# A change to a kernel

A Trainium2 kernel in Tile for eight cores. Each change is traced through the code before it is run; then its result is given, and at the end why.

## The inputs

From the reference program:

~~~python
D_MODEL = 1024
BATCH = 1
SEQ = 1024
DEPTH = 1
FOX_HEAD_DIM = 64
FOX_HEADS = (D_MODEL // 2) // FOX_HEAD_DIM
FOX_WIDTH = FOX_HEADS * FOX_HEAD_DIM
RET_HEAD_DIM = 128
RET_HEADS = (D_MODEL - FOX_WIDTH) // RET_HEAD_DIM
RET_WIDTH = RET_HEADS * RET_HEAD_DIM
MIX_WIDTH = FOX_WIDTH + RET_WIDTH
D_FF = 256 * int(math.ceil(8 * D_MODEL / 3 / 256))
CONV_WIDTH = 3
Q_BLOCK = 128
RET_CHUNK = 128
ROPE_BASE = 10000.0
LN_EPS = 1e-5
GN_EPS = 1e-6
ALPHA = (2 * DEPTH) ** 0.25
BETA = (8 * DEPTH) ** -0.25
IN_SIZES = [FOX_WIDTH, FOX_WIDTH, FOX_WIDTH, FOX_HEADS,
            RET_WIDTH, RET_WIDTH, RET_WIDTH, RET_WIDTH]
IN_COLS = sum(IN_SIZES)
IN_SPLITS = [int(v) for v in np.cumsum(IN_SIZES)[:-1]]
kernel_name = "fox_retnet_hymba_deepnorm_adaln_layer"
_drawn_inputs = setup_float32
def setup_float32(seed: int = 0) -> dict:
    key = jax.random.key(0)
    ks = jax.random.split(key, 16)
    f32 = jnp.float32
    x = jax.random.normal(ks[0], (BATCH, SEQ, D_MODEL), f32)
    c = jax.random.normal(ks[1], (BATCH, D_MODEL), f32)
    w_ada = jax.random.normal(ks[2], (DEPTH, D_MODEL, 6 * D_MODEL), f32) * D_MODEL ** -0.5
    b_ada = 0.01 * jax.random.normal(ks[3], (DEPTH, 6 * D_MODEL), f32)
    col_scale = np.ones((IN_COLS,), np.float32)
    fv0 = 2 * FOX_WIDTH
    col_scale[fv0:fv0 + FOX_WIDTH] = BETA
    rv0 = 3 * FOX_WIDTH + FOX_HEADS + 2 * RET_WIDTH
    col_scale[rv0:rv0 + RET_WIDTH] = BETA
    w_in = (jax.random.normal(ks[4], (DEPTH, D_MODEL, IN_COLS), f32)
            * D_MODEL ** -0.5 * jnp.asarray(col_scale))
    b_f = 2.0 + 0.1 * jax.random.normal(ks[5], (DEPTH, FOX_HEADS), f32)
    w_out = jax.random.normal(ks[6], (DEPTH, MIX_WIDTH, D_MODEL), f32) * MIX_WIDTH ** -0.5 * BETA
    ln1_g = 1.0 + 0.02 * jax.random.normal(ks[7], (DEPTH, D_MODEL), f32)
    ln1_b = 0.02 * jax.random.normal(ks[8], (DEPTH, D_MODEL), f32)
    w_up = jax.random.normal(ks[9], (DEPTH, D_MODEL, 2 * D_FF), f32) * D_MODEL ** -0.5 * BETA
    conv_w = jax.random.normal(ks[10], (DEPTH, CONV_WIDTH, 2 * D_FF), f32) * CONV_WIDTH ** -0.5
    conv_b = 0.02 * jax.random.normal(ks[11], (DEPTH, 2 * D_FF), f32)
    w_down = jax.random.normal(ks[12], (DEPTH, D_FF, D_MODEL), f32) * D_FF ** -0.5 * BETA
    ln2_g = 1.0 + 0.02 * jax.random.normal(ks[13], (DEPTH, D_MODEL), f32)
    ln2_b = 0.02 * jax.random.normal(ks[14], (DEPTH, D_MODEL), f32)
    return {"x": x, "c": c, "w_ada": w_ada, "b_ada": b_ada, "w_in": w_in,
            "b_f": b_f, "w_out": w_out, "ln1_g": ln1_g, "ln1_b": ln1_b,
            "w_up": w_up, "conv_w": conv_w, "conv_b": conv_b, "w_down": w_down,
            "ln2_g": ln2_g, "ln2_b": ln2_b}
def setup_float32(seed=0):
    import zlib
    import numpy as np
    out = dict(_drawn_inputs(seed))
    spreads = {}
    factors = {'b_ada': 8.0,
     'b_f': 64.0,
     'ln1_g': 7.872,
     'ln1_b': 8.283,
     'conv_b': 8.0,
     'ln2_g': 7.517,
     'ln2_b': 7.871}
    for name, (base, spread) in spreads.items():
        noise = np.random.default_rng([zlib.crc32(name.encode()), seed]).standard_normal(out[name].shape)
        drawn = base * np.exp(spread * noise) if base else spread * noise
        out[name] = __import__('jax').numpy.asarray(drawn.astype(out[name].dtype))
    for name, factor in factors.items():
        out[name] = (out[name] * factor).astype(out[name].dtype)
    return out
def setup_inputs():
    return {k: jnp.asarray(v).astype(jnp.bfloat16) for k, v in setup_float32(0).items()}
~~~

## The kernel

This version passes the check below.

~~~python
import math
import numpy as np
import ml_dtypes
import concourse.bass as bass
from concourse import mybir
from concourse.kernels.custom_comms.mesh import tile_mesh_alltoall_device
from concourse.kernels.custom_comms.operand import get_peer_info
from concourse.libnrt import ArmIdentity
P = 128
BF = mybir.dt.bfloat16
F32 = mybir.dt.float32
ACTF = mybir.ActivationFunctionType
ALU = mybir.AluOpType
AX = mybir.AxisListType
GROUPS = [list(range(8))]
ALPHA = 2.0 ** 0.25
D = 1024
DFF = 2816
NT = 22
GATE = 9
WARM0 = 8
WARM1 = 6
WARM2 = 6
WARM3 = 6
def input_shard_spec():
    return {}
def _const_tables():
    bf = ml_dtypes.bfloat16
    p = np.arange(P)
    ident = np.eye(P, dtype=np.float32)
    causal_kq = (p[:, None] <= p[None, :]).astype(np.float32)
    neg_qk = np.where(p[None, :] > p[:, None], -1e30, 0.0).astype(np.float32)
    neg_kq = np.where(p[:, None] > p[None, :], -1e30, 0.0).astype(np.float32)
    cb = np.concatenate([ident, causal_kq, neg_qk, neg_kq], axis=1).astype(bf)
    pos = np.arange(1024, dtype=np.float64)
    inv = 10000.0 ** (-np.arange(0, 128, 2, dtype=np.float64) / 128)
    ang = pos[:, None] * inv[None, :]
    c, s = np.cos(ang), np.sin(ang)
    tabs = []
    for h in range(4):
        lg = np.log1p(-np.exp2(-5.0 - h))
        gq = np.exp(pos * lg)[:, None]
        gk = np.exp(-pos * lg)[:, None] * 128.0 ** -0.5
        t = np.stack([c * gq, c * gk, s * gq, s * gk], axis=1)
        t = t.reshape(8, P, 4, 64).transpose(1, 0, 2, 3)
        tabs.append(t)
    tabs = np.stack(tabs, axis=0)
    tabs = tabs.reshape(4, P, 2, 4 * 4 * 64).transpose(0, 2, 1, 3).reshape(8 * P, 4 * 4 * 64).astype(bf)
    flag = np.ones((8, P, 4), np.float32)
    flag[0, :, 0] = 0.0
    flag[0::2, :, 1] = 0.0
    flag[1::2, :, 2] = 0.0
    return cb, tabs, flag.reshape(8 * P, 4)
def kernel(tc, ins, outs):
    nc = tc.nc
    cb_np, tabs_np, flag_np = _const_tables()
    cb_d = nc.inline_tensor(cb_np, name="cb_d")
    tabs_d = nc.inline_tensor(tabs_np, name="tabs_d")
    flag_d = nc.inline_tensor(flag_np, name="flag_d")
    x_d = ins["x"][0]
    win = ins["w_in"][0].rearrange("(k p) n -> p k n", p=P)
    wada = ins["w_ada"][0].rearrange("(p k) n -> p k n", k=8)
    wout_d = ins["w_out"][0]
    wup_d = ins["w_up"][0].rearrange("(k p) n -> p k n", p=P)
    wdn_d = ins["w_down"][0].rearrange("(t p) n -> p t n", p=P)
    out_d = outs[0][0]
    sp = nc.sync
    g = nc.gpsimd
    v = nc.vector
    act = nc.scalar
    pe = nc.tensor
    perm = tc.alloc_tile_pool(name="perm", bufs=1)
    pB = tc.alloc_tile_pool(name="pB", bufs=1)
    psB = tc.alloc_tile_pool(name="psB", bufs=1, space=bass.MemoryType.PSUM)
    def small(shape, name, dt=F32, pool=None):
        return (pool or pB).tile(shape, dt, name=name)
    def ps(shape, dt=F32):
        return psB.tile(shape, dt, name="g", tag="g", bufs=6)
    def sync_dep(a, b):
        tc.add_manual_dep(a.ins, b.ins.name,
                          mybir.DependencyInfo(mybir.DependencyClass.Sync, mybir.DependencyReason.DATA),
                          reason="order")
    def order_dep(a, b):
        tc.add_manual_dep(a.ins, b.ins.name,
                          mybir.DependencyInfo(mybir.DependencyClass.NoSync, mybir.DependencyReason.DATA),
                          reason="order")
    act.preload_act_table_set("natural_log_exp_and_others")
    vA = pB.tile([48, P], BF, name="vA")
    g.dma_start(out=vA[:], in_=ins["b_ada"][0].rearrange("(a b) -> a b", b=P))
    bfall = pB.tile([P, 8], BF, name="bfall")
    g.dma_start(out=bfall[:], in_=ins["b_f"][0:1, :].partition_broadcast(P))
    cT = pB.tile([P, 8], BF, name="cT")
    sp.dma_start(out=cT[:], in_=ins["c"][0].rearrange("(p k) -> p k", k=8))
    cb = perm.tile([P, 4, P], BF, name="cb")
    xv = x_d.rearrange("(b p) d -> p b d", p=P)
    xt = pB.tile([P, 8, D], BF, name="xt")
    for b in range(2):
        sp.dma_start(out=xt[:, b, :], in_=xv[:, b, :])
    pid = nc.sync.partition_id()
    head = pid // 2
    pid_pe = nc.tensor.partition_id()
    pid_a = nc.scalar.partition_id()
    pid_v = nc.vector.partition_id()
    warm = perm.tile([P, 512], BF, name="warm")
    g.memset(warm[:], 0.0)
    def warmup(pool, n, tag="g", bufs=6):
        t_ = pool.tile([P, 512], F32, name="wm", tag=tag, bufs=bufs)
        for _ in range(n):
            pe.matmul(t_[:], lhsT=warm[:, 0:128], rhs=warm[:], start=True, stop=True)
    wa1 = pB.tile([P, 8, 256], BF, name="wa1", tag="wa1")
    sp.dma_start(out=wa1[:], in_=wada[:, :, bass.ds(pid * 256, 256)])
    sp.dma_start(out=cb[:], in_=cb_d[:].rearrange("p (a b) -> p a b", a=4))
    ident, caus, negqk, negkq = (cb[:, i, :] for i in range(4))
    chain = []
    DEPTH = 3
    EARLY = 3
    def pre(out, in_, depth=DEPTH, **kw):
        i = sp.dma_start(out=out, in_=in_, **kw)
        if len(chain) >= depth:
            sync_dep(i, chain[-depth])
        chain.append(i)
        return i
    flag = perm.tile([P, 4], F32, name="flag")
    sp.dma_start(out=flag[:], in_=flag_d[bass.ds(pid * 128, 128), :])
    for b in range(2, 4):
        pre(xt[:, b, :], xv[:, b, :], depth=EARLY)
    wqk = pB.tile([P, 8, 128], BF, name="wqk")
    pre(wqk[:, :, 0:64], win[:, :, bass.ds(pid * 64, 64)], depth=EARLY)
    pre(wqk[:, :, 64:128], win[:, :, bass.ds(512 + pid * 64, 64)], depth=EARLY)
    wrA = pB.tile([P, 8, 65], BF, name="wrA")
    pre(wrA[:, :, 0:64], win[:, :, bass.ds(1024 + pid * 64, 64)], depth=EARLY)
    pre(wrA[:, :, 64:65], win[:, :, bass.ds(1536 + pid, 1)], allow_slow_non_contiguous=True)
    for b in range(4, 8):
        pre(xt[:, b, :], xv[:, b, :])
    wrB = pB.tile([P, 8, 512], BF, name="wrB")
    for j, c0 in enumerate((2056, 2568, 1544, 3080)):
        pre(wrB[:, :, 128 * j:128 * j + 128], win[:, :, bass.ds(c0 + head * 128, 128)])
    tabs = pB.tile([P, 4, 4, 64], BF, name="tabs")
    pre(tabs[:], tabs_d[bass.ds(pid * 128, 128), :].rearrange("p (b f e) -> p b f e", b=4, f=4))
    wa2 = pB.tile([P, 8, 512], BF, name="wa2")
    pre(wa2[:, 0:4, :], wada[:, 0:4, bass.ds(2048 + pid * 512, 512)])
    pre(wa2[:, 4:8, :], wada[:, 4:8, bass.ds(2048 + pid * 512, 512)])
    vD = pB.tile([60, P], BF, name="vD")
    g.dma_start(out=vD[0:44, :], in_=ins["conv_b"][0].rearrange("(a b) -> a b", b=P))
    g.dma_start(out=vD[44:52, :], in_=ins["ln1_g"][0].rearrange("(a b) -> a b", b=P))
    g.dma_start(out=vD[52:60, :], in_=ins["ln1_b"][0].rearrange("(a b) -> a b", b=P))
    vB = pB.tile([P, P], BF, name="vB")
    vC = pB.tile([4, P], BF, name="vC")
    cwr = ins["conv_w"][0].rearrange("i (t b) -> (i t) b", b=P)
    g.dma_start(out=vB[:], in_=cwr[0:128, :])
    g.dma_start(out=vC[:], in_=cwr[128:132, :])
    lrow = perm.tile([1, 2 * D], BF, name="lrow")
    g.dma_start(out=lrow[0:1, 0:D], in_=ins["ln2_g"][0:1, :])
    g.dma_start(out=lrow[0:1, D:2 * D], in_=ins["ln2_b"][0:1, :])
    xh = pB.tile([2, D], BF, name="xh")
    pre(xh[:], x_d[bass.ds(((pid + 7) % 8) * 128 + 126, 2), :])
    wo = perm.tile([P, 8, D], BF, name="wo", tag="wo")
    for r in range(4):
        pre(wo[:, 4 + r, :], wout_d[512 + 128 * r:640 + 128 * r, :])
    for r in range(8):
        pre(wo[16 * r:16 * r + 16, 0:4, :], wout_d[64 * r:64 * r + 64, :].rearrange("(a b) n -> b a n", a=4))
    wu = []
    wu_tiles = {}
    late = []
    def load_wu(j, pool, defer=False):
        ab = []
        for s in range(2):
            if j < 2:
                w = wuA[:, 2 * j + s, :, :]
            else:
                w = pool.tile([P, 8, 256], BF, name=f"wu{j}_{s}")[:]
            src = wup_d[:, :, DFF * s + 256 * j:DFF * s + 256 * j + 256]
            if defer:
                late.append((w, src))
            else:
                for kk in range(2):
                    pre(w[:, 4 * kk:4 * kk + 4, :], src[:, 4 * kk:4 * kk + 4, :])
            ab.append(w)
        wu.append(ab)
    wuA = perm.tile([P, 4, 8, 256], BF, name="wuA", tag="wuA")
    for j in range(9):
        load_wu(j, perm, defer=j >= GATE)
    e0 = small([P, 8], "e0")
    v.tensor_single_scalar(e0[:], cT[:], -80.0, ALU.max)
    act.activation(e0[:], e0[:], ACTF.Exp, scale=-1.0)
    v.tensor_scalar_add(e0[:], e0[:], 1.0)
    v.reciprocal(e0[:], e0[:])
    cs = small([P, 8], "cs", BF)
    v.tensor_tensor(cs[:], cT[:], e0[:], ALU.mult)
    warmup(psB, WARM0)
    pm = ps([P, 512])
    for j in range(2):
        for k in range(8):
            pe.matmul(pm[:, j:j + 1], lhsT=wa1[:, k, 128 * j:128 * j + 128], rhs=cs[:, k:k + 1],
                      start=k == 0, stop=k == 7)
    m1 = perm.tile([P, 2], F32, name="m1")
    v.tensor_copy(m1[:], pm[:, 0:2])
    M1 = perm.tile([P, 8, 2], F32, name="M1")
    with tc.collective(replica_groups=GROUPS, shared_outs=[M1[:]], sems=1) as cc:
        inc = cc.remote_dma_broadcast_einops(M1[:], m1[:], remote_sem=cc.sems[0], repeat="R p f -> S p R f")
        cc.wait_inc(cc.sems[0], inc, acquire=[M1[:]])
    bada = perm.tile([P, 48], F32, name="bada")
    pv = ps([P, 1024], BF)
    pe.transpose(pv[:, 0:48], vA[:], ident[0:48, 0:48])
    v.tensor_copy(bada[:], pv[:, 0:48])
    hTt = pB.tile([P, 8, 1024], BF, name="hT")
    hT = [hTt[:, :, 0:512], hTt[:, :, 512:1024]]
    def xT(h):
        pts = []
        for kk in range(4):
            pt = ps([P, 1024], BF)
            pts.append(pt)
        for b in range(4):
            for k in range(8):
                c0 = 512 * (k % 2) + 128 * b
                pe.transpose(pts[k // 2][:, c0:c0 + 128], xt[:, 4 * h + b, 128 * k:128 * k + 128], ident)
        return pts
    def xE(h, pts):
        ops = []
        for k in range(8):
            src = pts[k // 2][:, 512 * (k % 2):512 * (k % 2) + 512]
            if k in (0, 2, 3, 5, 6):
                ops.append(lambda k=k, src=src: v.tensor_scalar(hT[h][:, k, :], src, sc1[:, k:k + 1], sh1[:, k:k + 1],
                                                                op0=ALU.mult, op1=ALU.add))
            else:
                ops.append(lambda k=k, src=src: act.activation(hT[h][:, k, :], src, ACTF.Identity,
                                                               scale=sc1[:, k:k + 1], bias=sh1[:, k:k + 1]))
        return ops
    def run(*lists):
        for i in range(max(len(l) for l in lists)):
            for l in lists:
                if i < len(l):
                    l[i]()
    tc_man = tc.manual_schedule(engines={mybir.EngineType.PE, mybir.EngineType.Activation, mybir.EngineType.DVE,
                                        mybir.EngineType.Pool})
    tc_man.__enter__()
    pts0 = xT(0)
    warmup(psB, WARM1)
    M1f = M1[:].rearrange("p r j -> p (r j)")
    sh1 = small([P, 8], "sh1")
    v.tensor_tensor(sh1[:], M1f[:, 0:8], bada[:, 0:8], ALU.add)
    sc1 = small([P, 8], "sc1")
    v.scalar_tensor_tensor(sc1[:], M1f[:, 8:16], 1.0, bada[:, 8:16], ALU.add, ALU.add)
    def hblk(k, i):
        return hT[i // 4][:, k, 128 * (i % 4):128 * (i % 4) + 128]
    vfx = pB.tile([P, 8, 65], BF, name="vfx")
    g.memset(vfx[:, :, 64:65], 1.0)
    qA = pB.tile([P, 1024], BF, name="qA")
    kA = pB.tile([P, 1024], BF, name="kA")
    g.memset(qA[64:128, :], 0.0)
    g.memset(kA[64:128, :], 0.0)
    g.memset(qA[64:67, :], 1.0)
    g.memset(kA[96:98, :], 1.0)
    on8 = small([P, 8], "on8")
    g.memset(on8[:], 1.0)
    causf = small([P, P], "causf")
    g.tensor_copy(causf[:], caus)
    onesf = small([P, P], "onesf")
    g.memset(onesf[:], 1.0)
    gneps = small([P, 1], "gneps")
    g.memset(gneps[:], 1e-6)
    lneps = perm.tile([P, 1], F32, name="lneps")
    g.memset(lneps[:], 1e-5)
    sendF = perm.tile([64, 8, 130], BF, name="sendF")
    sendR = perm.tile([P, 8, 130], BF, name="sendR")
    recvF = perm.tile([P, 4, 130], BF, name="recvF")
    recvR = perm.tile([P, 4, 2, 130], BF, name="recvR", tag="recvR")
    g.memset(sendF[:, 0, 0:2], 0.0)
    g.memset(sendR[:, 0, 0:2], 0.0)
    ones = perm.tile([P, P], BF, name="ones")
    g.memset(ones[:], 1.0 / D)
    onesb = perm.tile([P, P], BF, name="onesb")
    g.memset(onesb[:], 1.0)
    zf = small([P, 8], "zf")
    bff = small([P, 8], "bff")
    v.tensor_copy(bff[:], bfall[:])
    bfo = small([P, 1], "bfo")
    held = {}
    def rowA_mm(i):
        pa = held["a", i] = ps([P, 4, 128])
        for ii in range(4):
            for k in range(8):
                pe.matmul(pa[:, ii, 0:65], lhsT=hblk(k, i + ii), rhs=wrA[:, k, :], start=k == 0, stop=k == 7)
    def rowA_ev(i):
        pa = held["a", i]
        act.copy(vfx[:, i:i + 4, 0:64], pa[:, :, 0:64])
        v.tensor_scalar(zf[:, i:i + 4].unsqueeze(2), pa[:, :, 64:65], bfo[:], None, op0=ALU.add)
    def qk_mm(h):
        pq = held["qk", h] = ps([P, 512])
        for k in range(8):
            pe.matmul(pq[:], lhsT=wqk[:, k, :], rhs=hT[h][:, k, :], start=k == 0, stop=k == 7)
    def qk_ev(h):
        pq = held["qk", h]
        act.activation(qA[0:64, 512 * h:512 * h + 512], pq[0:64, :], ACTF.Copy, scale=0.125)
        v.tensor_copy(kA[0:64, 512 * h:512 * h + 512], pq[64:128, :])
    mixF = pB.tile([P, 8, 64], BF, name="mixF", tag="wa1")
    mixR = pB.tile([P, 4, P], BF, name="mixR")
    negm = small([P, 8], "negm")
    negp = small([P, 4, 2], "negp")
    mspl = pB.tile([P, 8, 2], BF, name="mspl")
    vrow = pB.tile([P, 4, 128], BF, name="vrow")
    psR = psB.tile([P, 512], F32, name="R")
    mv = pB.tile([P, 4, 2], F32, name="mv")
    rg = pB.tile([P, 4, P], F32, name="rg")
    Rall = perm.tile([P, 8, P], BF, name="Rall")
    Rt = perm.tile([P, P], BF, name="Rt")
    Rf = pB.tile([P, P], BF, name="Rf")
    kTs = pB.tile([P, 4, P], BF, name="kTs")
    qTs = pB.tile([P, 4, P], BF, name="qTs")
    kr = pB.tile([P, 4, 2, 64], BF, name="kr")
    qr = pB.tile([P, 4, 2, 64], BF, name="qr")
    own0 = (pid_pe % 2) * 512
    def rowB_half(j, part, ii):
        if ii == 0:
            held["b", j, part] = ps([P, 2, 256])
        pb = held["b", j, part]
        for k in range(8):
            pe.matmul(pb[:, ii, :], lhsT=hTt[:, k, bass.ds(own0 + 128 * (2 * j + ii), 128)],
                      rhs=wrB[:, k, 256 * part:256 * part + 256], start=k == 0, stop=k == 7)
    def rowB_ev(j, part):
        pb = held["b", j, part]
        a = slice(2 * j, 2 * j + 2)
        raw = held["raw", j, part] = pB.tile([P, 2, 2, 64], BF, name="raw", tag="raw", bufs=3)
        act.copy(raw[:].rearrange("p a b c -> p a (b c)"), pb[:, :, 0:128])
        if part:
            v.tensor_single_scalar(rg[:, a, :], pb[:, :, 128:256], -40.0, ALU.max)
        else:
            act.copy(vrow[:, a, :], pb[:, :, 128:256])
    def rope(j, part):
        raw = held["raw", j, part]
        a = slice(2 * j, 2 * j + 2)
        cosb = tabs[:, a, 1 - part, :].unsqueeze(2).to_broadcast([P, 2, 2, 64])
        sinb = tabs[:, a, 3 - part, :].unsqueeze(2).to_broadcast([P, 2, 2, 64])
        t1 = pB.tile([P, 2, 2, 64], BF, name="t1", tag="t1", bufs=2)
        t2 = pB.tile([P, 2, 2, 64], BF, name="t2", tag="t2", bufs=2)
        rr = qr if part else kr
        return [lambda: v.tensor_tensor(t1[:], raw[:], cosb, ALU.mult),
                lambda: v.tensor_tensor(t2[:], raw[:], sinb, ALU.mult),
                lambda: v.tensor_tensor(rr[:, a, 0, :], t1[:, :, 0, :], t2[:, :, 1, :], ALU.subtract),
                lambda: v.tensor_tensor(rr[:, a, 1, :], t1[:, :, 1, :], t2[:, :, 0, :], ALU.add)]
    def retT(part):
        ptr = ps([P, 1024], BF)
        for i in range(4):
            pe.transpose(ptr[:, 128 * i:128 * i + 128], (qr if part else kr)[:, i, :, :].rearrange("p a b -> p (a b)"),
                         ident)
        act.copy((qTs if part else kTs)[:].rearrange("p a b -> p (a b)"), ptr[:, 0:512])
    sms = {}
    Rbs = {}
    def retR(i):
        pe.matmul(psR[:, 0:128], lhsT=kr[:, i, :, :].rearrange("p a b -> p (a b)"), rhs=vrow[:, i, :],
                  start=i == 0, stop=True, skip_group_check=True)
        if i < 3:
            Rbs[i + 1] = pB.tile([P, P], BF, name="Rb", tag="Rb", bufs=3)
            act.copy(Rbs[i + 1][:], psR[:, 0:128])
        else:
            act.copy(Rt[:], psR[:, 0:128])
            with tc.collective(replica_groups=GROUPS, shared_outs=[Rall[:]], sems=1) as cc:
                inc = cc.remote_dma_broadcast_einops(Rall[:], Rt[:], remote_sem=cc.sems[0],
                                                     repeat="R p f -> S p R f")
                cc.wait_inc(cc.sems[0], inc, acquire=[Rall[:]])
    sm = pB.tile([P, 4, P], BF, name="sm")
    def retS(j):
        pst = ps([P, 512])
        for ii in range(2):
            i = 2 * j + ii
            pe.matmul(pst[:, 128 * ii:128 * ii + 128], lhsT=kTs[:, i, :], rhs=qTs[:, i, :], start=True, stop=True)
        v.tensor_tensor(sm[:, 2 * j:2 * j + 2, :], pst[:, 0:256].rearrange("p (a b) -> p a b", a=2),
                        caus.unsqueeze(1).to_broadcast([P, 2, P]), ALU.mult)
    def retF():
        act.activation(Rf[:], Rall[:, bass.ds((pid_a + 7) % 8, 1), :].rearrange("p a b -> p (a b)"), ACTF.Copy,
                       scale=flag[:, 1:2])
    rsd = small([P, 4], "rsd")
    sgt = pB.tile([P, 4, P], F32, name="sgt")
    def retO_mm(j):
        po = held["o", j] = ps([P, 512])
        for ii in range(2):
            i = 2 * j + ii
            pi = po[:, 128 * ii:128 * ii + 128]
            pe.matmul(pi, lhsT=sm[:, i, :], rhs=vrow[:, i, :], start=True, stop=False)
            if i:
                pe.matmul(pi, lhsT=qTs[:, i, :], rhs=Rbs[i][:], start=False, stop=False)
            pe.matmul(pi, lhsT=qTs[:, i, :], rhs=Rf[:], start=False, stop=True)
    def retO_st(j):
        po = held["o", j]
        for ii in range(2):
            bs = held["bs", ii] = pB.tile([P, 6], F32, name="bs", tag="bs", bufs=4)
            v.bn_stats(bs[:], po[:, 128 * ii:128 * ii + 128])
        for ii in range(2):
            v.bn_aggr(mv[:, 2 * j + ii, :], held["bs", ii][:])
        a = slice(2 * j, 2 * j + 2)
        act.activation(rsd[:, a], mv[:, a, 1], ACTF.Ln, bias=gneps[:])
        act.activation(rsd[:, a], rsd[:, a], ACTF.Exp, scale=-0.5)
    def retO_fin(j):
        po = held["o", j]
        a = slice(2 * j, 2 * j + 2)
        for ii in range(2):
            i = 2 * j + ii
            v.tensor_scalar(sgt[:, i, :], po[:, 128 * ii:128 * ii + 128], mv[:, i, 0:1], rsd[:, i:i + 1],
                            op0=ALU.subtract, op1=ALU.mult)
        v.tensor_tensor(mixR[:, a, :], sgt[:, a, :], rg[:, a, :], ALU.mult)
    def mixRT():
        ptm = ps([P, 1024], BF)
        for ii in range(4):
            pe.transpose(ptm[:, 128 * ii:128 * ii + 128], mixR[:, ii, :], ident)
        pm4 = ptm[:, 0:512].rearrange("p (a b) -> p a b", a=4)
        v.tensor_scalar(sendR[:, 0:4, 2:130], pm4, flag[:, 2:3], None, op0=ALU.mult)
        v.tensor_scalar(sendR[:, 4:8, 2:130], pm4, flag[:, 1:2], None, op0=ALU.mult)
        v.tensor_scalar(sendR[:, 1:5, 0:2], pm4[:, :, 126:128], flag[:, 2:3], None, op0=ALU.mult)
        v.tensor_scalar(sendR[:, 5:8, 0:2], pm4[:, 0:3, 126:128], flag[:, 1:2], None, op0=ALU.mult)
        tile_mesh_alltoall_device(tc, recvR[:].rearrange("p a b f -> p (a b) f"), sendR[:], replica_groups=GROUPS)
    def p1_mm(i):
        n = 128 * (i + 1)
        lq = qA[0:67, 128 * i:128 * i + 128]
        held["p", i] = []
        for c0 in range(0, n, 512):
            c1 = min(c0 + 512, n)
            s1 = ps([P, 512])
            last = c1 == n
            pe.matmul(s1[:, 0:c1 - c0], lhsT=lq, rhs=kA[0:67, c0:c1], start=True, stop=not last)
            if last:
                pe.matmul(s1[:, c1 - c0 - 128:c1 - c0], lhsT=ident, rhs=negqk, start=False, stop=True)
            held["p", i].append((s1, c0, c1))
    def p1_red(i):
        for s1, c0, c1 in held["p", i]:
            dst = negm[:, i:i + 1] if i < 4 else negp[:, i - 4, c0 // 512:c0 // 512 + 1]
            v.tensor_reduce(dst, s1[:, 0:c1 - c0], AX.X, ALU.max, negate=True)
    def mr_split(gi):
        a = slice(4 * gi, 4 * gi + 4)
        if gi:
            v.tensor_tensor(negm[:, a], negp[:, :, 0], negp[:, :, 1], ALU.min)
        v.tensor_copy(mspl[:, a, 0], negm[:, a])
        v.tensor_tensor(mspl[:, a, 1], negm[:, a], mspl[:, a, 0], ALU.subtract)
    def mr_mm(gi):
        pmr = held["mr", gi] = ps([P, 1024], BF)
        for i in range(4):
            pe.transpose(pmr[0:2, 128 * i:128 * i + 128], mspl[:, 4 * gi + i, :], ident)
    def mr_ev(gi):
        v.tensor_copy(qA[96:98, 512 * gi:512 * gi + 512], held["mr", gi][0:2, 0:512])
    fpt = [{}, {}]
    fpo = {}
    def fs(gi, j):
        q0 = max(512 * gi, 128 * j)
        n = 512 * gi + 512 - q0
        st = ps([P, 512])
        diag = j >= 4 * gi
        pe.matmul(st[:, 0:n], lhsT=kA[0:98, 128 * j:128 * j + 128], rhs=qA[0:98, q0:q0 + n],
                  start=True, stop=not diag)
        if diag:
            pe.matmul(st[:, 0:128], lhsT=ident, rhs=negkq, start=False, stop=True)
        pt = pB.tile([P, 512], BF, name="pt", tag="pt", bufs=10)
        act.activation(pt[:, 0:n], st[:, 0:n], ACTF.Exp)
        fpt[gi][j] = (pt, q0)
    def pvb(gi, ii):
        if ii == 0:
            fpo[gi] = psB.tile([P, 4, 128], F32, name="O", tag="O")
        po = fpo[gi]
        i = 4 * gi + ii
        for j in range(i + 1):
            pt, q0 = fpt[gi][j]
            pe.matmul(po[:, ii, 0:65], lhsT=pt[:, 128 * i - q0:128 * i - q0 + 128], rhs=vfx[:, j, :],
                      start=j == 0, stop=j == i)
    def fnorm(gi):
        po = fpo[gi]
        rc = pB.tile([P, 4], F32, name="rc", tag="rc", bufs=2)
        v.reciprocal(rc[:], po[:, :, 64])
        v.tensor_tensor(mixF[:, 4 * gi:4 * gi + 4, :], po[:, :, 0:64],
                        rc[:].unsqueeze(2).to_broadcast([P, 4, 64]), ALU.mult)
    last = []
    def mixT(gi):
        ptm = ps([P, 1024], BF)
        for ii in range(4):
            pe.transpose(ptm[0:64, 128 * ii:128 * ii + 128], mixF[:, 4 * gi + ii, :], ident)
        pm4 = ptm[0:64, 0:512].rearrange("p (a b) -> p a b", a=4)
        last.append(v.tensor_copy(sendF[:, 4 * gi:4 * gi + 4, 2:130], pm4))
        m = 4 if gi == 0 else 3
        act.copy(sendF[:, 4 * gi + 1:4 * gi + 1 + m, 0:2], pm4[:, 0:m, 126:128])
    spl = pB.tile([P, 8, 3], BF, name="spl")
    lf = small([P, 8], "lf")
    lfs = {}
    def lf_a(h, between=()):
        n = 4 * h + 4
        a = slice(4 * h, n)
        az = small([P, 4], f"az{h}")
        v.scalar_tensor_tensor(az[:], zf[:, a], -1.0, zf[:, a], ALU.mult, ALU.max)
        act.activation(az[:], az[:], ACTF.Exp, scale=-1.0)
        act.activation(az[:], az[:], ACTF.Ln, bias=1.0)
        for f in between:
            f()
        v.scalar_tensor_tensor(lf[:, a], zf[:, a], 0.0, az[:], ALU.min, ALU.subtract)
        lfi = small([P, n], f"lfi{h}")
        v.tensor_tensor_scan(lfi[:], on8[:, 0:n], lf[:, 0:n], 0.0, ALU.mult, ALU.add)
        v.tensor_tensor(lfi[:], lfi[:], lf[:, 0:n], ALU.subtract)
        lfs[h] = lfi
    def lf_b_mm(h):
        a = slice(4 * h, 4 * h + 4)
        pc = held["pc", h] = ps([P, 512])
        pe.matmul(pc[:, 0:4], lhsT=causf[:], rhs=lf[:, a], start=True, stop=False)
        pe.matmul(pc[:, 0:4], lhsT=onesf[:], rhs=lfs[h][:, a], start=False, stop=True)
    def lf_b_ops(h):
        a = slice(4 * h, 4 * h + 4)
        pc = held["pc", h]
        r0 = small([P, 4], f"r0{h}")
        r1 = small([P, 4], f"r1{h}")
        return [lambda: v.tensor_scalar_mul(r0[:], pc[:, 0:4], -1.0),
                lambda: v.tensor_copy(spl[:, a, 0], r0[:]),
                lambda: v.tensor_tensor(r1[:], r0[:], spl[:, a, 0], ALU.subtract),
                lambda: v.tensor_copy(spl[:, a, 1], r1[:]),
                lambda: v.tensor_tensor(spl[:, a, 2], r1[:], spl[:, a, 1], ALU.subtract)]
    def lf_c_mm(h):
        pcr = held["pcr", h] = ps([P, 1024], BF)
        for j in range(4):
            pe.transpose(pcr[0:3, 128 * j:128 * j + 128], spl[:, 4 * h + j, :], ident)
    def lf_c_ev(h):
        v.tensor_copy(kA[64:67, 512 * h:512 * h + 512], held["pcr", h][0:3, 0:512])
    eg = pB.tile([P, 4, P], F32, name="eg")
    def warmR(n):
        for _ in range(n):
            pe.matmul(psR[:], lhsT=warm[:, 0:128], rhs=warm[:], start=True, stop=True, skip_group_check=True)
    def silu_a(j):
        a = slice(2 * j, 2 * j + 2)
        act.activation(eg[:, a, :], rg[:, a, :], ACTF.Exp, scale=-1.0)
        act.activation(eg[:, a, :], eg[:, a, :], ACTF.Ln, bias=1.0)
        act.activation(eg[:, a, :], eg[:, a, :], ACTF.Exp, scale=-1.0)
    def silu_b(j):
        a = slice(2 * j, 2 * j + 2)
        v.tensor_tensor(rg[:, a, :], rg[:, a, :], eg[:, a, :], ALU.mult)
    m2 = perm.tile([P, 4], F32, name="m2")
    M2 = perm.tile([P, 8, 4], F32, name="M2")
    MB = perm.tile([P, 32], F32, name="MB")
    VD = perm.tile([P, 60], F32, name="VD")
    CW = perm.tile([P, 132], F32, name="CW")
    cbias, l1g, l1b = VD[:, 0:44], VD[:, 44:52], VD[:, 52:60]
    g1c = MB[:, 0:8]
    ga2 = perm.tile([P, 8], F32, name="ga2")
    gb2 = perm.tile([P, 8], F32, name="gb2")
    ga2f = perm.tile([P, 8], F32, name="ga2f")
    gb2f = perm.tile([P, 8], F32, name="gb2f")
    xaT = perm.tile([P, 8, 130], F32, name="xaT")
    def mod2(part, st={}):
        if part == 0:
            st["p"] = ps([P, 512])
        for j in range(2 * part, 2 * part + 2):
            for k in range(8):
                pe.matmul(st["p"][:, j:j + 1], lhsT=wa2[:, k, 128 * j:128 * j + 128], rhs=cs[:, k:k + 1],
                          start=k == 0, stop=k == 7)
        if part == 1:
            v.tensor_copy(m2[:], st["p"][:, 0:4])
            with tc.collective(replica_groups=GROUPS, shared_outs=[M2[:]], sems=1) as cc:
                inc = cc.remote_dma_broadcast_einops(M2[:], m2[:], remote_sem=cc.sems[0],
                                                     repeat="R p f -> S p R f")
                cc.wait_inc(cc.sems[0], inc, acquire=[M2[:]])
    def vecs():
        pv = ps([P, 1024], BF)
        pe.transpose(pv[:, 0:60], vD[:], ident[0:60, 0:60])
        pe.transpose(pv[:, 128:256], vB[:], ident)
        pe.transpose(pv[:, 256:260], vC[:], ident[0:4, 0:4])
        v.tensor_copy(VD[:], pv[:, 0:60])
        v.tensor_copy(CW[:], pv[:, 128:260])
    def mod2_post():
        v.tensor_tensor(MB[:], M2[:].rearrange("p r j -> p (r j)"), bada[:, 16:48], ALU.add)
        v.scalar_tensor_tensor(ga2[:], MB[:, 16:24], 1.0, l1g, ALU.add, ALU.mult)
        v.scalar_tensor_tensor(gb2[:], MB[:, 16:24], 1.0, l1b, ALU.add, ALU.mult)
        v.tensor_tensor(gb2[:], gb2[:], MB[:, 8:16], ALU.add)
        v.tensor_scalar_mul(ga2f[:], ga2[:], flag[:, 0:1])
        v.tensor_scalar_mul(gb2f[:], gb2[:], flag[:, 0:1])
    def xaT_f():
        pxo = ps([P, 1024], BF)
        for k in range(8):
            pe.transpose(pxo[:, 128 * k:128 * k + 128], xt[:, bass.ds(pid_pe, 1), 128 * k:128 * k + 128].rearrange("p a b -> p (a b)"), ident)
        act.activation(xaT[:, :, 2:130], pxo[:].rearrange("p (a b) -> p a b", a=8), ACTF.Copy, scale=ALPHA)
        pxh = ps([P, 1024], BF)
        for k in range(8):
            pe.transpose(pxh[:, 2 * k:2 * k + 2], xh[:, 128 * k:128 * k + 128], ident[0:2, 0:2])
        act.activation(xaT[:, :, 0:2], pxh[:, 0:16].rearrange("p (a b) -> p a b", a=8), ACTF.Copy, scale=ALPHA)
    run(xE(0, pts0))
    v.tensor_copy(bfo[:], bff[:, bass.ds(pid_v, 1)])
    qk_mm(0)
    rowA_mm(0)
    qk_ev(0)
    rowA_ev(0)
    pts1 = xT(1)
    lf_a(0)
    lf_b_mm(0)
    run(xE(1, pts1), lf_b_ops(0))
    qk_mm(1)
    lf_c_mm(0)
    rowA_mm(4)
    lf_c_ev(0)
    qk_ev(1)
    p1_mm(0)
    p1_mm(1)
    rowA_ev(4)
    lf_a(1, [lambda: p1_red(0), lambda: p1_red(1)])
    rowB_half(0, 0, 0)
    rowB_half(0, 0, 1)
    lf_b_mm(1)
    p1_mm(2)
    p1_mm(3)
    rowB_ev(0, 0)
    xaT_f()
    run(lf_b_ops(1), [lambda: p1_red(2), lambda: p1_red(3)] + rope(0, 0))
    rowB_half(1, 0, 0)
    mr_split(0)
    mod2(0)
    lf_c_mm(1)
    mr_mm(0)
    rowB_half(1, 0, 1)
    lf_c_ev(1)
    mr_ev(0)
    rowB_ev(1, 0)
    run(rope(1, 0))
    retR(0)
    p1_mm(4)
    fs(0, 0)
    retR(1)
    p1_red(4)
    rowB_half(0, 1, 0)
    retR(2)
    fs(0, 1)
    p1_mm(5)
    p1_red(5)
    rowB_half(0, 1, 1)
    retR(3)
    fs(0, 2)
    fs(0, 3)
    rowB_ev(0, 1)
    silu_a(0)
    p1_mm(6)
    p1_red(6)
    retT(0)
    rowB_half(1, 1, 0)
    run(rope(0, 1))
    p1_mm(7)
    p1_red(7)
    rowB_half(1, 1, 1)
    rowB_ev(1, 1)
    silu_a(1)
    pvb(0, 0)
    pvb(0, 1)
    mr_split(1)
    run(rope(1, 1))
    pvb(0, 2)
    pvb(0, 3)
    mod2(1)
    warmR(2)
    mr_mm(1)
    mr_ev(1)
    warmR(2)
    retF()
    fs(1, 0)
    fs(1, 1)
    retT(1)
    fs(1, 2)
    fs(1, 3)
    fnorm(0)
    silu_b(0)
    retS(0)
    retS(1)
    fs(1, 4)
    fs(1, 5)
    mixT(0)
    retO_mm(0)
    retO_mm(1)
    fs(1, 6)
    fs(1, 7)
    silu_b(1)
    retO_st(0)
    retO_st(1)
    retO_fin(0)
    retO_fin(1)
    pvb(1, 0)
    pvb(1, 1)
    pvb(1, 2)
    pvb(1, 3)
    fnorm(1)
    mixRT()
    mixT(1)
    vecs()
    mod2_post()
    with tc.collective(replica_groups=GROUPS, shared_outs=[recvF[:]], sems=1, stream="fox") as cc:
        inc = cc.remote_dma_broadcast_einops(recvF[:], sendF[:], remote_sem=cc.sems[0],
                                             rearrange="R (a b) S f -> S (R b) a f", sizes={"a": 4, "b": 16})
        cc.wait_inc(cc.sems[0], inc, acquire=[recvF[:]])
    psB.release()
    pB.release()
    pD = tc.alloc_tile_pool(name="pD", bufs=1, reuse_waits="tile")
    psD = tc.alloc_tile_pool(name="psD", bufs=1, space=bass.MemoryType.PSUM, reuse_waits="tile")
    def bcast(out, mms, eng, i):
        pg = psD.tile([P, 512], F32, name="pg", tag=f"y{i % 2}")
        for c, (lhsT, rhs) in mms:
            pe.matmul(pg[:, c], lhsT=lhsT, rhs=rhs, start=True, stop=True)
        eng(out, pg[:])
    lnb2 = []
    for j in range(2):
        t_ = pD.tile([P, D], BF, name=f"ln2_{j}")
        for hf in range(2):
            bcast(t_[:, 512 * hf:512 * hf + 512],
                  [(slice(0, 512), (onesb[0:1, :], lrow[0:1, D * j + 512 * hf:D * j + 512 * hf + 512]))],
                  act.copy if hf else v.tensor_copy, hf)
        lnb2.append(t_)
    lng, lnb = lnb2
    g2c = pD.tile([P, 8], BF, name="g2c")
    v.tensor_copy(g2c[:], MB[:, 24:32])
    g2b = pD.tile([P, D], F32, name="g2b")
    for hf in range(2):
        bcast(g2b[:, 512 * hf:512 * hf + 512],
              [(slice(128 * q, 128 * q + 128), (g2c[:, 4 * hf + q:4 * hf + q + 1].to_broadcast([P, P]), ident))
               for q in range(4)], act.copy, hf)
    wmt = psD.tile([P, 512], F32, name="wmt", tag="y0")
    for _ in range(WARM2):
        pe.matmul(wmt[:], lhsT=warm[:, 0:128], rhs=warm[:], start=True, stop=True)
    tc_man.__exit__(None, None, None)
    zT = pD.tile([P, 8, 130], BF, name="zT")
    zq = pD.tile([P, 8, 130], BF, name="zq")
    pst = psD.tile([P, 2, 256], F32, name="pst", tag="st")
    pst2 = psD.tile([P, 512], F32, name="pst2", tag="y2")
    first_mm = []
    pe_last = [None]
    mixS = pD.tile([P, 4, 130], BF, name="mixS")
    v.tensor_tensor(mixS[:], recvR[:, :, 0, :], recvR[:, :, 1, :], ALU.add)
    pzs = [psD.tile([P, 2, 256], F32, name="pz", tag="u", bufs=4) for _ in range(4)]
    for dt in range(8):
        for s in range(4):
            pe.matmul(pzs[dt // 2][:, dt % 2, 0:130], lhsT=wo[:, 4 + s, 128 * dt:128 * dt + 128],
                      rhs=mixS[:, s, :], start=dt % 2 == 0 and s == 0, stop=False, skip_group_check=True)
    def oproj(dt):
        pz = pzs[dt // 2][:, dt % 2, 0:130]
        for s in range(4):
            m = pe.matmul(pz, lhsT=wo[:, s, 128 * dt:128 * dt + 128], rhs=recvF[:, s, :], start=False, stop=s == 3,
                          skip_group_check=True)
            first_mm.append(m)
        v.scalar_tensor_tensor(zT[:, dt, :], pz, g1c[:, dt:dt + 1], xaT[:, dt, :], ALU.mult, ALU.add)
        act.square(zq[:, dt, :], zT[:, dt, :])
    def stat(dt):
        pe.matmul(pst[:, 0, 0:130], lhsT=ones[:], rhs=zT[:, dt, :], start=dt == 0, stop=dt == 7)
        pe_last[0] = pe.matmul(pst2[:, 0:130], lhsT=ones[:], rhs=zq[:, dt, :], start=dt == 0, stop=dt == 7)
    for dt in range(8):
        oproj(dt)
        if dt >= 2:
            stat(dt - 2)
    stat(6)
    stat(7)
    last_stat = [pe_last[0]]
    load_wu(9, pD, defer=True)
    load_wu(10, pD, defer=True)
    gate = [0]
    def late_load(out, in_):
        h_ = out.shape[1] // 2
        for q in range(2):
            pre(out[:, h_ * q:h_ * q + h_, :], in_[:, h_ * q:h_ * q + h_, :])
    for w, src in late:
        late_load(w, src)
    wd = []
    for j in range(11):
        w = pD.tile([P, 2, D], BF, name=f"wd{j}")
        late_load(w[:], wdn_d[:, 2 * j:2 * j + 2, :])
        wd.append(w)
    man2 = tc.manual_schedule(engines={mybir.EngineType.Activation, mybir.EngineType.DVE})
    man2.__enter__()
    mu = pD.tile([P, 130], BF, name="mu")
    var = pD.tile([P, 130], F32, name="var")
    act.square(var[:], pst[:, 0, 0:130])
    v.tensor_copy(mu[:], pst[:, 0, 0:130])
    v.tensor_tensor(var[:], pst2[:, 0:130], var[:], ALU.subtract)
    v.tensor_single_scalar(var[:], var[:], 0.0, ALU.max)
    act.activation(var[:], var[:], ACTF.Ln, bias=lneps[:])
    rstd = pD.tile([P, 130], BF, name="rstd")
    act.activation(rstd[:], var[:], ACTF.Exp, scale=-0.5)
    tT = pD.tile([P, 8, 130], BF, name="tT")
    hh = pD.tile([P, 8, 2], BF, name="hh")
    h2 = pD.tile([P, 8, 130], BF, name="h2")
    x1T = pD.tile([P, 8, 128], BF, name="x1T")
    v.tensor_tensor(tT[:], zT[:], mu[:].unsqueeze(1).to_broadcast([P, 8, 130]), ALU.subtract)
    v.tensor_tensor(hh[:], tT[:, :, 0:2], ga2f[:].unsqueeze(2).to_broadcast([P, 8, 2]), ALU.mult)
    v.tensor_tensor(hh[:], hh[:], rstd[:, 0:2].unsqueeze(1).to_broadcast([P, 8, 2]), ALU.mult)
    v.tensor_tensor(h2[:, :, 0:2], hh[:], gb2f[:].unsqueeze(2).to_broadcast([P, 8, 2]), ALU.add)
    for q in range(4):
        a = slice(2 * q, 2 * q + 2)
        v.tensor_tensor(tT[:, a, 2:130], tT[:, a, 2:130], rstd[:, 2:130].unsqueeze(1).to_broadcast([P, 2, 128]),
                        ALU.mult)
        d0, d1 = 2 * q, 2 * q + 1
        v.tensor_scalar(h2[:, d0, 2:130], tT[:, d0, 2:130], ga2[:, d0:d0 + 1], gb2[:, d0:d0 + 1],
                        op0=ALU.mult, op1=ALU.add)
        act.activation(h2[:, d1, 2:130], tT[:, d1, 2:130], ACTF.Identity, scale=ga2[:, d1:d1 + 1],
                       bias=gb2[:, d1:d1 + 1])
    act.preload_act_table_set("gelu_and_others")
    for dt in range(8):
        v.tensor_scalar(x1T[:, dt, :], tT[:, dt, 2:130], l1g[:, dt:dt + 1], l1b[:, dt:dt + 1],
                        op0=ALU.mult, op1=ALU.add)
    man2.__exit__(None, None, None)
    wmt2 = psD.tile([P, 512], F32, name="wmt2", tag="y0")
    for _ in range(WARM3):
        w_ = pe.matmul(wmt2[:], lhsT=warm[:, 0:128], rhs=warm[:], start=True, stop=True)
        order_dep(w_, last_stat[0])
    py = [psD.tile([P, 512], F32, name="py0", tag="y0"),
          psD.tile([P, 256], F32, name="py1", tag="y1"),
          psD.tile([P, 256], F32, name="py2", tag="y2")]
    ycol = [(0, 512), (512, 768), (768, 1024)]
    gT = pD.tile([P, NT, 128], BF, name="gT")
    def up_mm(pu, t, ks):
        for s in range(2):
            for k in ks:
                pe.matmul(pu[s], lhsT=wu[t // 2][s][:, k, 128 * (t % 2):128 * (t % 2) + 128], rhs=h2[:, k, :],
                          start=k == 0, stop=k == 7)
    y1_last = [None]
    def up_post(pu, t):
        ys = []
        for s in range(2):
            c = NT * s + t
            y1 = pD.tile([P, 128], F32, name=f"y1{s}", tag=f"y1{s}", bufs=2)
            y1_last[0] = act.activation(y1[:], pu[s][:, 2:130], ACTF.Identity, scale=CW[:, 88 + c:89 + c],
                           bias=cbias[:, c:c + 1])
            y2 = pD.tile([P, 128], F32, name=f"y2{s}", tag=f"y2{s}", bufs=2)
            v.scalar_tensor_tensor(y2[:], pu[s][:, 1:129], CW[:, 44 + c:45 + c], y1[:], ALU.mult, ALU.add)
            y3 = pD.tile([P, 128], F32, name=f"y3{s}", tag=f"y3{s}", bufs=2)
            v.scalar_tensor_tensor(y3[:], pu[s][:, 0:128], CW[:, c:c + 1], y2[:], ALU.mult, ALU.add)
            ys.append(y3)
        return ys
    def up_fin(ys, t):
        ga = pD.tile([P, 128], F32, name="ga", tag="ga", bufs=2)
        act.activation(ga[:], ys[0][:], ACTF.Gelu)
        g.tensor_tensor(gT[:, t, :], ga[:], ys[1][:], ALU.mult)
    def new_pu():
        t_ = psD.tile([P, 2, 256], F32, name="u2", tag="u", bufs=4)
        return [t_[:, 0, 0:130], t_[:, 1, 0:130]]
    def down(t, c):
        c0, c1 = ycol[c]
        pe.matmul(py[c][:], lhsT=gT[:, t, :], rhs=wd[t // 2][:, t % 2, c0:c1], start=t == 0, stop=t == NT - 1)
    zx = perm.tile([P, 2, D], F32, name="zx", tag="wo")
    z2, xr = zx[:, 0, :], zx[:, 1, :]
    bst = pD.tile([P, 4, 6], F32, name="bst")
    def zchunk(c):
        c0, c1 = ycol[c]
        a = slice(c0, c1)
        v.tensor_tensor(z2[:, a], py[c][:], g2b[:, a], ALU.mult)
        v.tensor_tensor(z2[:, a], z2[:, a], xr[:, a], ALU.add)
        for q in range(c0 // 256, c1 // 256):
            v.bn_stats(bst[:, q, :], z2[:, 256 * q:256 * q + 256])
    PRE = 2
    pus = [[psD.tile([P, 512], F32, name="u1", tag="u", bufs=4)[:, 0:130] for _ in range(2)] for _ in range(PRE)]
    for k in range(8):
        for t in range(PRE):
            up_mm(pus[t], t, [k])
    for t in range(PRE):
        up_fin(up_post(pus[t], t), t)
    LAG = 8
    for t in range(PRE, NT):
        pu = new_pu()
        up_mm(pu, t, range(8))
        up_fin(up_post(pu, t), t)
        if t >= LAG:
            down(t - LAG, 0)
        if t == 5:
            ptx = psD.tile([P, 1024], BF, name="tx", tag="st")
            for dt in range(8):
                pe.transpose(ptx[:, 128 * dt:128 * dt + 128], x1T[:, dt, :], ident)
            xc = act.activation(xr, ptx[:], ACTF.Copy, scale=ALPHA)
            order_dep(xc, y1_last[0])
    for t in range(NT - LAG, NT):
        down(t, 0)
    act.preload_act_table_set("natural_log_exp_and_others")
    zchunk(0)
    for c in (1, 2):
        for t in range(NT):
            down(t, c)
        zchunk(c)
    mv2 = pD.tile([P, 2], F32, name="mv2")
    v.bn_aggr(mv2[:], bst[:])
    rs2 = pD.tile([P, 1], F32, name="rs2")
    act.activation(rs2[:], mv2[:, 1:2], ACTF.Ln, bias=lneps[:])
    act.activation(rs2[:], rs2[:], ACTF.Exp, scale=-0.5)
    og = perm.tile([P, D], BF, name="og", tag="recvR")
    for hf in range(2):
        a = slice(512 * hf, 512 * hf + 512)
        v.scalar_tensor_tensor(z2[:, a], z2[:, a], mv2[:, 0:1], lng[:, a], ALU.subtract, ALU.mult)
        v.scalar_tensor_tensor(og[:, a], z2[:, a], rs2[:], lnb[:, a], ALU.mult, ALU.add)
    allo = perm.tile([P, 8, D], BF, name="allo", tag="wuA")
    g.memset(allo[:], 0.0)
    phys = {(a.node_id_4, a.logical): a.pa for a in (ArmIdentity(k, n=512) for k in range(512))}
    with tc.collective(replica_groups=GROUPS, shared_outs=[allo[:]], sems=1) as cc:
        for arm in tc.SwitchCoreId([mybir.EngineType.Pool]):
            rank = arm.logical % 8
            root = phys[arm.node_id_4, arm.logical - rank]
            if rank:
                peer = get_peer_info(arm.pa, root)
                cc.remote_dma(allo[:, rank, :], og[:], remote_sem=cc.sems[0], pid=peer.peer_pid,
                              routing_id=peer.peer_routing_id, dma_engine_mask=peer.peer_dma_mask)
            else:
                total = 0
                for r in range(1, 8):
                    src = phys[arm.node_id_4, arm.logical + r]
                    total += bin(get_peer_info(src, root).peer_dma_mask).count("1")
                cc.wait_entry_barrier(synchronizes=[allo[:]])
                cc.wait_inc(cc.sems[0], total, acquire=[allo[:]])
    sp.dma_start(out=out_d[0:128, :], in_=og[:])
    sp.dma_start(out=out_d[128:1024, :].rearrange("(r p) d -> p r d", p=P), in_=allo[:, 1:8, :])
    psD.release()
    pD.release()
    perm.release()
~~~

## The check

Each version is built for the chip and then run in the instruction-level simulator with its race detector on. The run must end, and the outputs must be finite and agree with the reference within bounds. A version can fail by a data race, a semaphore race, a deadlock, NaN or inf, wrong values, a read of memory that it has not written, or a refusal by the build. The simulator fills memory that was never written with NaN and refuses most reads of bytes that still belong to an earlier tile. Tile gives a tile its slot at its first write; tiles of one tag take their slots in the order in which the code first writes them, while other ready work may be reordered; a deadlock over slots is found when the kernel is built. The race detector takes semaphore waits and drains, with what follows from them, as order. Queue order serves between TensorE's matmuls and transposes, except in the row-tile case below; on another engine it does not order a compute instruction's write after an earlier compute instruction's read, whatever the distance. It also counts as data races, when nothing orders them, two engines on one PSUM bank and 32-partition quadrant, reads included; two matmuls from different row tiles of one tiling mode into one bank and quadrant; and two Pool instructions in which different Q7 cores both read or both write the same 16 partitions, the cores being counted from each operand's start partition. A wait on an engine's compute instruction covers its earlier compute instructions. Most reads of SBUF or PSUM bytes last written under another tensor's name are refused, padding included.

## Change 1, to the kernel above

~~~diff
--- before.py
+++ after.py
@@ -875,10 +875,9 @@
         v.scalar_tensor_tensor(z2[:, a], z2[:, a], mv2[:, 0:1], lng[:, a], ALU.subtract, ALU.mult)
         v.scalar_tensor_tensor(og[:, a], z2[:, a], rs2[:], lnb[:, a], ALU.mult, ALU.add)
     allo = perm.tile([P, 8, D], BF, name="allo", tag="wuA")
-    g.memset(allo[:], 0.0)
     phys = {(a.node_id_4, a.logical): a.pa for a in (ArmIdentity(k, n=512) for k in range(512))}
     with tc.collective(replica_groups=GROUPS, shared_outs=[allo[:]], sems=1) as cc:
-        for arm in tc.SwitchCoreId([mybir.EngineType.Pool]):
+        for arm in tc.SwitchCoreId([mybir.EngineType.Pool, mybir.EngineType.SP]):
             rank = arm.logical % 8
             root = phys[arm.node_id_4, arm.logical - rank]
             if rank:
@@ -891,9 +890,9 @@
                     src = phys[arm.node_id_4, arm.logical + r]
                     total += bin(get_peer_info(src, root).peer_dma_mask).count("1")
                 cc.wait_entry_barrier(synchronizes=[allo[:]])
+                sp.dma_start(out=out_d[0:128, :], in_=og[:])
                 cc.wait_inc(cc.sems[0], total, acquire=[allo[:]])
-    sp.dma_start(out=out_d[0:128, :], in_=og[:])
-    sp.dma_start(out=out_d[128:1024, :].rearrange("(r p) d -> p r d", p=P), in_=allo[:, 1:8, :])
+                sp.dma_start(out=out_d[128:1024, :].rearrange("(r p) d -> p r d", p=P), in_=allo[:, 1:8, :])
     psD.release()
     pD.release()
     perm.release()
~~~

### Trace

1. Hunks in order.
 - Hunk 1a deletes `g.memset(allo[:], 0.0)`, the only local write of `allo` (perm, tag `wuA`).
 - Hunk 1b adds `mybir.EngineType.SP` to the engines of `tc.SwitchCoreId`.
 - Hunk 2 moves both output DMAs into the `else` arm (rank 0): the `og` DMA between `wait_entry_barrier` and `wait_inc`, the `allo[:, 1:8, :]` DMA after `wait_inc`.

2. Deleted memset, contents. Were the zeros needed? Peers write `allo[:, rank, :]` for rank 1 to 7, each [128, 1024] BF16, 2048 bytes per partition. Rank 1 fills slice 1, rank 4 slice 4, rank 7 slice 7. The read is `allo[:, 1:8, :]`, exactly those seven. Slice 0 is written by nobody and read by nobody. In the old code ranks 1 to 7 also read `allo`, and there only the zeros were defined; that read now sits under `rank == 0`. No read of unwritten bytes remains.

3. Deleted memset, slot. `allo` takes 8*1024*2 = 16384 bytes, `wuA` 4*8*256*2 = 16384. Readers of `wuA` are the up matmuls for t = 0 to 3 through `wu[0]` and `wu[1]`. The memset used to be the first write and so carried the wait for those reads. Can a peer's write now land while a slow root still reads `wuA`? The collective declares `shared_outs=[allo[:]]`. `M1`, `M2`, `Rall` and `recvF` have no prior local write either, so the declaration itself acts as a write that gives a tile its slot; a tile without one would have no address for a peer. That write inherits the release of `wuA`, and the ready signal follows it.
 There is also a data path for rank 0's own bytes, but none forces a peer to wait for rank 0's matmuls: each peer only needs its own `og`. The closing order is therefore the entry handshake of `shared_outs`, whose internals are not printed.

4. Ranks 1 to 7. Each still executes `cc.remote_dma(allo[:, rank, :], og[:], ...)` on Pool. Its local `allo` is only an address and is never read. `og` is written by DVE in two halves, before the collective, and the source read is the same as before. Their `out_d` is now untouched. Formerly those cores stored their own rows at 0:128 and zeros below, which cannot equal the full reference, so rank 0's output is the one compared.

5. `og` DMA in the arm. It reads `og` [128, 1024] on SP and writes `out_d[0:128, :]`; legal for an SP DMA, same dtype. Its producer is the DVE `scalar_tensor_tensor` into `og[:, a]`, tracked by Tile as it was for `remote_dma` in an arm. It does not touch `allo`, so its place before `wait_inc` creates no hazard. Two readers of `og` on different ranks do not conflict.

6. `allo` DMA in the arm. Does SP wait for the arrivals? `cc.wait_inc(cc.sems[0], total, acquire=[allo[:]])` makes later accessors of `allo` depend on that wait; rank 0 sums the mask bits over r = 1 to 7, unchanged. With SP listed in the switch, an SP instruction may live in the arm, and Tile supplies the Pool to SP semaphore, since the block is not `tile_critical`. Program order alone would not serve across engines, but the acquire is a tracked dependency. The two stores go to rows 0:128 and 128:1024, disjoint.

7. Could SP and Pool deadlock? SP's earlier DMAs are loads whose consumers precede `og`; none needs the arm. Ranks 1 to 7 have an empty SP arm. Pool's barrier wait does not depend on SP's `og` store. No cycle appears. Completion increments that occur only in one arm are for the switch to balance; nothing printed shows otherwise, and only the kernel tail follows.

8. Space and PSUM: no tile, tag or bank is added.

9. Weighing: no certain fault was found. The riskiest access is the `allo[:, 1:8, :]` read inside the arm, closed by `cc.wait_inc(..., acquire=[allo[:]])`; next is the peers' write over `wuA`'s old slot, closed by `shared_outs=[allo[:]]`. What remains open is how the switch handles a second engine. The forecast is a pass, with a race on the reused slot as the main alternative.

Verdict before the run: it passes the check (chance of passing: 66 in 100).

### Result

The version passed the check.

## Why change 1 passed

A near version read memory that it had not written, or went out of bounds:

~~~text
concourse.bass_interp.WorkerFailure: Worker process crashed during simulation: 6 (exit code 1)
Worker 6 raised RuntimeError: Attempt to read data for sbuf tensor allo_2085 (id: 326) accessed memory that's potentially conflicting with
- wuA_177 (line 180, id: 25)
~~~

From that version to this one:

~~~diff
--- before.py
+++ after.py
@@ -878,5 +878,5 @@
     phys = {(a.node_id_4, a.logical): a.pa for a in (ArmIdentity(k, n=512) for k in range(512))}
     with tc.collective(replica_groups=GROUPS, shared_outs=[allo[:]], sems=1) as cc:
-        for arm in tc.SwitchCoreId([mybir.EngineType.Pool]):
+        for arm in tc.SwitchCoreId([mybir.EngineType.Pool, mybir.EngineType.SP]):
             rank = arm.logical % 8
             root = phys[arm.node_id_4, arm.logical - rank]
@@ -891,7 +891,7 @@
                     total += bin(get_peer_info(src, root).peer_dma_mask).count("1")
                 cc.wait_entry_barrier(synchronizes=[allo[:]])
+                sp.dma_start(out=out_d[0:128, :], in_=og[:])
                 cc.wait_inc(cc.sems[0], total, acquire=[allo[:]])
-    sp.dma_start(out=out_d[0:128, :], in_=og[:])
-    sp.dma_start(out=out_d[128:1024, :].rearrange("(r p) d -> p r d", p=P), in_=allo[:, 1:8, :])
+                sp.dma_start(out=out_d[128:1024, :].rearrange("(r p) d -> p r d", p=P), in_=allo[:, 1:8, :])
     psD.release()
     pD.release()
~~~

The change removes `g.memset(allo[:], 0.0)`, the only local write of `allo`, whose slot (tag `wuA`) earlier held `wuA`. The easiest break is a read of `allo` on a core that receives nothing. In the near version `out_d[128:1024, :]` was stored from `allo[:, 1:8, :]` after the switch, on every core. The peers write only into the root, so on the other ranks nobody had written those bytes under the name `allo`; worker 6 was refused with "accessed memory that's potentially conflicting with - wuA_177". The message fits the check's rule: most reads of a tensor may not meet bytes still belonging to an earlier one.

Here that store stands in the `else` arm, so only rank 0 executes it. There `cc.wait_inc(cc.sems[0], total, acquire=[allo[:]])` makes this core's later reads of `allo` wait for the announced count, though the call itself holds no engine. Ranks 1 to 7 write slices 1 to 7, exactly those read; slice 0 is never read. The added `mybir.EngineType.SP` accompanies SP instructions inside the arm.

For the peers' writes over the old `wuA` bytes on the root, the code names `allo` in `shared_outs=[allo[:]]` and in `cc.wait_entry_barrier(synchronizes=[allo[:]])`; that handshake is not printed, but the passing run reported no conflict there.

On a chip. No chip run of this version is shown, and a pass in the simulator leaves that open.

The trace in hindsight. The forecast was right. Step 2 decided it: only rank 0 still reads `allo`, and the seven slices read are the seven written. Step 6 is right that the acquire makes the later store wait for the arm's count, but false where it has Tile supply a Pool to SP semaphore for that wait: `wait_inc` as written runs nothing on Pool, so the store waits for the collective's own count.

Step 7's finding that no cycle appears agrees with the run. Recounted: 8\*1024\*2 and 4\*8\*256\*2 are both 16384 bytes.

Step 3 rested on unprinted handshake code and passed over `wait_entry_barrier`, which names `allo`; step 7 left the switch's balancing to a guess. The pass settles both doubts for the simulator alone.

To carry over. When a local clear of a receive buffer is dropped, check that every core that still reads the buffer receives all the slices it reads, and that the read waits for the arrival count.
